# A change to a kernel

A Trainium2 kernel in Tile for eight cores. Each change is traced through the code before it is run; then its result is given, and at the end why.

## The inputs

From the reference program:

~~~python
D_MODEL = 1024
BATCH = 1
SEQ = 256
DEPTH = 2
GLA_HEADS = 4
GLA_KEY = D_MODEL // 2
GLA_VAL = D_MODEL
GLA_DK = GLA_KEY // GLA_HEADS
GLA_DV = GLA_VAL // GLA_HEADS
GLA_GATE_RANK = 16
GLA_TAU = 16.0
GLA_CHUNK = 64
GLA_SPLITS = (GLA_KEY, GLA_KEY, GLA_VAL, GLA_VAL, GLA_GATE_RANK)
GLA_COLS = 2 * GLA_KEY + 2 * GLA_VAL + GLA_GATE_RANK
RWKV_DIM = D_MODEL // 2
RWKV_HEAD = 64
RWKV_HEADS = RWKV_DIM // RWKV_HEAD
RWKV_DECAY_RANK = 64
RWKV_A_RANK = 64
RWKV_G_RANK = 128
RWKV_SPLITS = (RWKV_DIM, RWKV_DECAY_RANK, RWKV_DIM, RWKV_DIM, RWKV_A_RANK, RWKV_G_RANK)
RWKV_COLS = 3 * RWKV_DIM + RWKV_DECAY_RANK + RWKV_A_RANK + RWKV_G_RANK
RWKV_LN_EPS = 64e-5
N_IN = GLA_COLS + RWKV_COLS + 2 * D_MODEL
FFN_DIM = ((8 * D_MODEL // 3 + 255) // 256) * 256
N_EXPERTS = 8
MOE_TOP_K = 2
MOE_FFN = 7 * D_MODEL // 2
N_DENSE = (DEPTH + 1) // 2
N_MOE = DEPTH // 2
NORM_EPS = 1e-6
kernel_name = 'hybrid_gla_rwkv7_moe_adaln'
~~~

The reference program's inputs, by name, type and shape, before any split over the cores:

~~~text
x: bfloat16 [1, 256, 1024]
c: bfloat16 [1, 1024]
w_ada: bfloat16 [2, 1024, 6144]
b_ada: bfloat16 [2, 6144]
ln1_g: bfloat16 [2, 1024]
ln2_g: bfloat16 [2, 1024]
w_in: bfloat16 [2, 1024, 6928]
gla_alpha_up: bfloat16 [2, 16, 512]
gla_alpha_b: bfloat16 [2, 512]
gla_norm_g: bfloat16 [2, 1024]
gla_w_o: bfloat16 [2, 1024, 1024]
rwkv_mu: bfloat16 [2, 1792]
rwkv_w0: bfloat16 [2, 512]
rwkv_w2: bfloat16 [2, 64, 512]
rwkv_a0: bfloat16 [2, 512]
rwkv_a2: bfloat16 [2, 64, 512]
rwkv_g2: bfloat16 [2, 128, 512]
rwkv_k_k: bfloat16 [2, 512]
rwkv_k_a: bfloat16 [2, 512]
rwkv_r_k: bfloat16 [2, 8, 64]
rwkv_lnx_g: bfloat16 [2, 512]
rwkv_lnx_b: bfloat16 [2, 512]
rwkv_w_o: bfloat16 [2, 512, 1024]
w_out: bfloat16 [2, 1024, 1024]
ffn_w1: bfloat16 [1, 1024, 2816]
ffn_w3: bfloat16 [1, 1024, 2816]
ffn_w2: bfloat16 [1, 2816, 1024]
moe_router: bfloat16 [1, 1024, 8]
moe_w1: bfloat16 [1, 8, 1024, 3584]
moe_w3: bfloat16 [1, 8, 1024, 3584]
moe_w2: bfloat16 [1, 8, 3584, 1024]
lnf_g: bfloat16 [1024]
~~~

## The kernel

This version passes the check below. Parts that the changes do not touch are left out, as marked.

~~~python
import math
from concourse import mybir, bass
from concourse.masks import make_identity
from concourse.kernels.custom_comms import mesh
A = mybir.AluOpType
F = mybir.ActivationFunctionType
BF = mybir.dt.bfloat16
F32 = mybir.dt.float32
HF = mybir.dt.float16
X = mybir.AxisListType.X
G8 = [list(range(8))]
ALL = ("core_a", "core_b", "hbm")
KAP = 0.5 * math.exp(-0.5)
NM = 9
H0 = 16
def input_shard_spec():
    s = {}
    for n in ("ln1_g", "ln2_g", "gla_norm_g", "rwkv_w0", "rwkv_a0", "rwkv_k_k", "rwkv_k_a", "rwkv_lnx_g", "rwkv_lnx_b"):
        s[n] = (None, ALL)
    for n in ("rwkv_w2", "rwkv_a2", "rwkv_g2", "gla_w_o", "rwkv_w_o", "w_out", "ffn_w1", "ffn_w3", "ffn_w2"):
        s[n] = (None, None, ALL)
    s["x"] = (None, None, ALL)
# ... lines 23 to 30 left out
def kernel(tc, ins, outs):
    nc = tc.nc
    V, S, P, D, Q = nc.vector, nc.scalar, nc.gpsimd, nc.sync, nc.tensor
# ... lines 34 to 38 left out
    cst = tc.sbuf_pool(name="cst", bufs=1)
# ... lines 40 to 42 left out
    with cst as cst, wts as wts, act as act, psp as psp:
        cnt = [0]
        def ps(tag="ps"):
            cnt[0] += 1
            return psp.tile([128, 512], F32, name=f"ps{cnt[0]}", tag=tag, bufs=5 if tag == "ps" else 3)
        CLS = ((64, "s64", 14), (256, "s256", 2), (512, "s512", 8), (1024, "s1k", 10), (2048, "s2k", 5), (4160, "s4k", 4))
        MCLS = ((64, "m64", 4), (256, "m256", 8), (512, "m512", 18), (1024, "m1k", 15), (1040, "mlam", 2))
        GCLS = ((256, "g256", 4), (512, "g512", 12), (1024, "g1k", 14))
        mix = [None]
        def at(shape, dt, name, bufs=1, cls=CLS):
            n = math.prod(shape[1:]) * (4 if dt == F32 else 2)
            cnt[0] += 1
            for lim, tag, b in cls:
                if n <= lim:
                    return (act if cls is CLS else mix[0]).tile(shape, dt, name=f"{name}_{cnt[0]}", tag=tag, bufs=b)
        def mt(shape, dt, name):
            return at(shape, dt, name, cls=MCLS)
        def gt(shape, dt, name):
            return at(shape, dt, name, cls=GCLS)
        with tc.manual_schedule(engines={mybir.EngineType.Activation, mybir.EngineType.PE, mybir.EngineType.Pool}):
            ident = cst.tile([128, 128], BF, name="ident")
            make_identity(nc, ident[:])
            mhalf = cst.tile([128, 2], F32, name="mhalf")
            V.memset(mhalf[:], -0.5)
            ones_f = cst.tile([128, 64], F32, name="ones_f")
            V.memset(ones_f[:], 1.0)
            identf = cst.tile([128, 128], F32, name="identf")
            V.tensor_copy(identf[:], ident[:])
            ones_b = cst.tile([128, 128], BF, name="ones_b")
            V.memset(ones_b[:], 1.0)
            zb = cst.tile([128, 128], BF, name="zb")
            V.memset(zb[:], 0.0)
            k8 = cst.tile([8, 128], BF, name="k8")
            V.memset(k8[:], 1.0 / 1024.0)
            c64 = cst.tile([64, 64], BF, name="c64")
            V.memset(c64[:], 1.0 / 64.0)
            cen = cst.tile([64, 64], BF, name="cen")
            V.tensor_tensor(out=cen[:], in0=ident[:64, :64], in1=c64[:], op=A.subtract)
            mstr = cst.tile([128, 2, 128], F32, name="mstr")
            minc = cst.tile([128, 2, 128], F32, name="minc")
            mlow = cst.tile([128, 2, 128], F32, name="mlow")
            ustr = cst.tile([128, 128], BF, name="ustr")
            smask = cst.tile([128, 256], F32, name="smask")
            eps6 = cst.tile([128, 1], F32, name="eps6")
            eps5 = cst.tile([128, 1], F32, name="eps5")
            epsl = cst.tile([128, 1], F32, name="epsl")
            iota = cst.tile([128, 256], F32, name="iota")
            pr = cst.tile([8, 8], F32, name="pr")
            prb = cst.tile([8, 8], F32, name="prb")
            sel8 = cst.tile([8, 128], BF, name="sel8")
            ones8 = cst.tile([8, 128], F32, name="ones8")
            oh = cst.tile([8, 1], F32, name="oh")
# ... lines 95 to 115 left out
            def after(x, y, sync=True):
                c = mybir.DependencyClass.Sync if sync else mybir.DependencyClass.NoSync
                tc.add_manual_dep(x.ins, y.ins.name, mybir.DependencyInfo(c, mybir.DependencyReason.DATA), reason="order")
            xtok = act.tile([128, 2, 128], BF, name="xtok")
            vrs = [cst.tile([128, 128], BF, name=f"vr{i}") for i in range(4)]
# ... lines 121 to 125 left out
            def vload(g, name, src, n, w=128, c0=0, new=True, eng=None):
                if new:
                    row[name] = (g, nrow[g])
                    nrow[g] += n
                r = row[name][1]
                (eng or P).dma_start(out=vrs[g][r:r + n, c0:c0 + w], in_=src)
            def bada(g, l, q, eng):
                vload(g, f"bada{l}", ins["b_ada"][l].rearrange("(s c) -> s c", s=6)[:, bass.ds(q * 128, 128)], 6, eng=eng)
# ... lines 134 to 138 left out
            MU = [("rk", [(0, True, 64), (576, True, 64)]), ("vw", [(1088, True, 64), (512, False, 64)]), ("ad", [(1600, False, 64)]),
                  ("gd", [(1664, False, 128)])]
            for nm, parts in MU:
                c0 = 0
                for i, (o, dyn, w) in enumerate(parts):
                    sl = bass.ds(ppid * 64 + o, w) if dyn else slice(o, o + w)
                    vload(1, "mu" + nm, ins["rwkv_mu"][:, sl], 2, w, c0, i == 0)
                    c0 += w
            for nm in ("k_k", "w0", "a0"):
                vload(1, nm, ins["rwkv_" + nm][:, :], 2, 64)
            def late_q():
                def add(name, src, w):
                    row[name] = (3, nrow[3])
                    nrow[3] += 2
                    r = row[name][1]
                    queue.append(lambda: (vrs[3][r:r + 2, 0:w], src))
                for nm in ("k_a", "lnx_g", "lnx_b"):
                    add(nm, ins["rwkv_" + nm][:, :], 64)
                add("r_k", ins["rwkv_r_k"][:, 0, :], 64)
                add("alb", ins["gla_alpha_b"][:, :], 128)
                add("gng", ins["gla_norm_g"][:, :], 128)
                add("ln2", ins["ln2_g"][:, :], 128)
            row["bada1"], row["lnf"] = (2, 0), (2, 6)
            nrow[2] = 7
            rtb = cst.tile([128, 8], BF, name="rtb")
            queue = []
            issued = []
            def pump(n, gate=None, depth=4):
                for _ in range(min(n, len(queue))):
                    dst, src = queue.pop(0)()
                    i = D.dma_start(out=dst, in_=src)
                    if issued:
                        after(i, issued[-1], False)
                    if gate is not None:
                        after(i, gate)
                        gate = None
                    if len(issued) >= depth and dst.free_size() > 128:
                        after(i, issued[-depth])
                    issued.append(i)
            wada = [None, None]
            ada_r = {}
            def ada_q(ss):
                def mk(s_):
                    def f():
                        if wada[0] is None:
                            wada[0] = wts.tile([128, 8, 2, 128], BF, name="wada0", tag="moe", bufs=NM)
                        return wada[0][:, :, s_, :], ins["w_ada"][0].rearrange("(k p) c -> p k c", p=128)[:, :, bass.ds(spid * 128 + s_ * 1024, 128)]
                    return f
                queue.extend(mk(s_) for s_ in ss)
            def ada_block_q(l, i, base, n):
                def mk(h):
                    def f():
                        if (l, i) not in ada_r:
                            ada_r[l, i] = wts.tile([128, 8, 128 * n], BF, name=f"wadr{l}{i}", tag="moe", bufs=NM)
                        return ada_r[l, i][:, 4 * h:4 * h + 4, :], ins["w_ada"][l].rearrange("(k p) c -> p k c", p=128)[:, 4 * h:4 * h + 4, bass.ds(spid * 128 * (4 if l == 0 else 6) + base, 128 * n)]
                    return f
                queue.extend([mk(0), mk(1)])
            def small_q():
                queue.append(lambda: (vrs[2][0:6, :], ins["b_ada"][1].rearrange("(s c) -> s c", s=6)[:, bass.ds(spid * 128, 128)]))
                queue.append(lambda: (vrs[2][6:7, :], ins["lnf_g"][:].unsqueeze(0)))
                queue.append(lambda: (rtb[:], ins["moe_router"][0]))
            win = [None, None]
            WCOL = {"k": (64, 3088 + 576, 64, 64), "r": (0, 3088, 64, 64), "wd": (192, 3088 + 512, 0, 64), "v": (128, 3088 + 1088, 64, 64),
# ... lines 202 to 204 left out
            WA = ("k", "r", "wd", "v", "ad", "pa", "gd")
            WB = ("ga", "gb", "pg", "vg", "kg", "q")
            def win_q(l, names):
                def mk(nm, h):
                    def f():
                        if win[l] is None:
                            win[l] = wts.tile([128, 8, 1280], BF, name=f"win{l}", tag="win")
                        d0, s0, mul, w = WCOL[nm]
                        sl = slice(s0, s0 + w) if mul == 0 else bass.ds((spid // 2) * 128 + s0, w) if mul < 0 else bass.ds(spid * mul + s0, w)
                        ks = slice(0, 8) if h is None else slice(4 * h, 4 * h + 4)
                        return win[l][:, ks, d0:d0 + w], ins["w_in"][l].rearrange("(k p) c -> p k c", p=128)[:, ks, sl]
                    return f
                for nm in names:
                    queue.extend([mk(nm, 0), mk(nm, 1)] if l == 1 and WCOL[nm][3] == 128 else [mk(nm, None)])
            lw = [{}, {}]
            LW = {"w2": ([64, 64], lambda l: ins["rwkv_w2"][l]), "a2": ([64, 64], lambda l: ins["rwkv_a2"][l]),
# ... lines 221 to 224 left out
            def lw_q(l, names):
                def mk(nm):
                    def f():
                        shp, src = LW[nm]
                        lw[l][nm] = wts.tile(shp, BF, name=f"{nm}{l}", tag=nm, bufs=1 if nm in ("wo", "rwo", "wout") else 2)
                        return lw[l][nm][:], src(l)
                    return f
                queue.extend(mk(nm) for nm in names)
            MT = [(0, 128), (128, 128), (256, 96)]
            fw = {}
            def ffn_q():
                def one(nm):
                    def f(h):
                        def g():
                            if nm not in fw:
                                fw[nm] = wts.tile([128, 8, 352], BF, name="f" + nm, tag="moe", bufs=NM)
                            return fw[nm][:, 4 * h:4 * h + 4, :], ins["ffn_" + nm][0].rearrange("(k p) c -> p k c", p=128)[:, 4 * h:4 * h + 4, :]
                        return g
                    return [f(0), f(1)]
                def two(j, m0, M):
                    def f():
                        if "w2" not in fw:
                            fw["w2"] = wts.tile([128, 3, 8, 128], BF, name="fw2", tag="moe", bufs=NM)
                        return fw["w2"][:M, j, :, :], ins["ffn_w2"][0].rearrange("(r q) c -> q r c", r=8)[m0:m0 + M]
                    return f
# ... lines 250 to 252 left out
            MSUB = 4
            def moe_src(n, fc, i):
                k0, kn = i * 8 // MSUB, 8 // MSUB
                if n == "w2":
                    src = ins["moe_w2"][0, 0][fc * 512:(fc + 1) * 512, :].rearrange("(f p) c -> p f c", p=128)
                    return slice(k0 // 2, (k0 + kn) // 2), src[:, k0 // 2:(k0 + kn) // 2, :]
                return slice(k0, k0 + kn), ins["moe_" + n][0, 0].rearrange("(k p) c -> p k c", p=128)[:, k0:k0 + kn, fc * 512:(fc + 1) * 512]
            def moe_tile(n, fc):
                shp = [128, 4, 1024] if n == "w2" else [128, 8, 512]
                nmox[0] += 1
                if NM < nmox[0] <= NM + 5:
                    return mox[0].tile(shp, BF, name=f"m{n}{fc}", tag="mox", bufs=5)
                return wts.tile(shp, BF, name=f"m{n}{fc}", tag="moe", bufs=NM)
            def moe_q(fc):
                def mk(n, i):
                    def f():
                        if (n, fc) not in mw:
                            if fc == 2 and n != "w1":
                                t = wts.tile([128, 2, 8, 512], BF, name="mwin", tag="win")
                                mw["w3", fc], mw["w2", fc] = t[:, 0, :, :], t[:, 1, :, :].rearrange("p k c -> p (k c)").rearrange("p (f c) -> p f c", f=4)
                            else:
                                mw[n, fc] = moe_tile(n, fc)[:]
                        sl, src = moe_src(n, fc, i)
                        return mw[n, fc][:, sl, :], src
                    return f
# ... lines 278 to 284 left out
            FREE = len(queue)
# ... lines 286 to 307 left out
            def columns(g):
                n = nrow[g]
                pv = ps()
                Q.matmul(pv[:, 0:n], lhsT=vrs[g][:n, :], rhs=ident[:n, :n], start=True, stop=True)
                vec = cst.tile([128, n], F32, name=f"vec{g}")
                V.tensor_copy(vec[:], pv[:, 0:n])
                hlf = cst.tile([128, n], F32, name=f"hlf{g}")
                V.tensor_scalar(out=hlf[:], in0=vec[:], scalar1=0.5, scalar2=None, op0=A.mult)
                t = {"vec": vec, "hlf": hlf}
                if g & 1:
                    t["omv"] = cst.tile([128, n], F32, name=f"omv{g}")
                    V.tensor_scalar(out=t["omv"][:], in0=vec[:], scalar1=-1.0, scalar2=1.0, op0=A.mult, op1=A.add)
                    t["omh"] = cst.tile([128, n], F32, name=f"omh{g}")
                    V.tensor_scalar(out=t["omh"][:], in0=vec[:], scalar1=-0.5, scalar2=1.0, op0=A.mult, op1=A.add)
                tabs[g] = t
            def vc(name, l=0, n=128, t="vec", a=0):
                g, r = row[name]
                return tabs[g][t][a:n, r + l:r + l + 1]
# ... lines 326 to 331 left out
            rkb = [cst.tile([64, 64], HF, name=f"rkb{l}") for l in range(2)]
            cth = cst.tile([128, 8], F32, name="cth")
            S.activation(out=cth[:], in_=tabs[0]["vec"][:, 0:8], func=F.Tanh, scale=0.5)
            cact = cst.tile([128, 8], HF, name="cact")
            V.scalar_tensor_tensor(out=cact[:], in0=cth[:], scalar=1.0, in1=tabs[0]["hlf"][:, 0:8], op0=A.add, op1=A.mult)
            mod = cst.tile([128, 2, 6], F32, name="mod")
            def adaln_first():
                for s_ in (1, 0):
                    pm = ps()
                    for k in range(8):
                        Q.matmul(pm[:, 0:1], lhsT=wada[0][:, k, s_, :], rhs=cact[:, k:k + 1], start=k == 0, stop=k == 7)
                    V.tensor_scalar(out=mod[:, 0, s_:s_ + 1], in0=pm[:, 0:1], scalar1=vc("bada0", s_), scalar2=None, op0=A.add)
            def adaln_rest(l):
                nb, s0 = (4, 2) if l == 0 else (6, 0)
                pm = ps()
                for i in range(nb):
                    t, o = (ada_r[0, 0], i) if l == 0 else (ada_r[1, i // 3], i % 3)
                    for k in range(8):
                        Q.matmul(pm[:, i:i + 1], lhsT=t[:, k, o * 128:(o + 1) * 128], rhs=cact[:, k:k + 1], start=k == 0, stop=k == 7)
                mo = cst.tile([128, nb], F32, name=f"mo{l}")
                V.tensor_copy(mo[:], pm[:, 0:nb])
                moA = cst.tile([128, 8, nb], F32, name=f"moA{l}")
                allgather(moA[:], mo[:], "R p f -> S p R f")
                g, r = row[f"bada{l}"]
                mv = moA[:].rearrange("p r s -> p (r s)").rearrange("p (s b) -> p s b", b=8)[:, :, bass.ds(vpid, 1)].rearrange("p s o -> p (s o)")
                V.tensor_tensor(out=mod[:, l, s0:6], in0=mv, in1=tabs[g]["vec"][:, r + s0:r + 6], op=A.add)
            gp = cst.tile([128, 4], F32, name="gp")
            gh = cst.tile([128, 4], F32, name="gh")
            def gains(l, i):
                s_, nm = ((1, "ln1"), (4, "ln2"))[i]
                V.scalar_tensor_tensor(out=gp[:, 2 * l + i:2 * l + i + 1], in0=mod[:, l, s_:s_ + 1], scalar=1.0, in1=vc(nm, l), op0=A.add, op1=A.mult)
            def gate_half(l):
                V.tensor_scalar(out=gh[:, 2 * l:2 * l + 1], in0=mod[:, l, 2:3], scalar1=0.5, scalar2=None, op0=A.mult)
            LN_SET, EXP_SET = "natural_log_exp_and_others", "exp_and_others"
            def allgather(dst, src, pat, sizes=None, stream=None):
                mesh.tile_mesh_allgather_device(tc, dst, src, pat, sizes, replica_groups=G8, stream=stream)
            NW = 19
            def rstd(xT, nm, nw=NW):
                sq = at([128, 256], BF, "sq", 2)
                S.activation(out=sq[:], in_=xT[:], func=F.Square)
                S.preload_act_table_set(LN_SET)
                p1 = ps()
                Q.matmul(p1[0:1, 0:256], lhsT=ones_b[:, 0:1], rhs=sq[:], start=True, stop=True)
                ss = at([1, 256], BF, "ss", 2)
                V.tensor_copy(ss[:], p1[0:1, 0:256])
                ss8 = at([8, 256], BF, "ss8", 2)
                allgather(ss8[:], ss[:], "R p f -> S (R p) f")
                warm(6)
                p2 = ps()
                Q.matmul(p2[:, 0:256], lhsT=k8[:], rhs=ss8[:], start=True, stop=True)
                warm(nw)
                lg = at([128, 256], F32, "lnms", 2)
                S.activation(out=lg[:], in_=p2[:, 0:256], func=F.Ln, bias=eps6[:, 0:1])
                rs = at([128, 256], F32, "rs", 2)
                S.activation(out=rs[:], in_=lg[:], func=F.Exp, scale=-0.5)
                return rs
            hT = [act.tile([128, 8, 272], HF, name="hT")] * 2
            for h in hT[:1]:
                V.memset(h[:, :, H0 - 1:H0], 0.0)
            def normed(l, which, nw=NW):
                i = 2 * l + which
                rs = rstd(xT_cur[0], f"{l}{which}", nw)
                xg = at([128, 256], F32, "xg", 2)
                P.tensor_scalar(out=xg[:], in0=xT_cur[0][:], scalar1=gp[:, i:i + 1], scalar2=None, op0=A.mult)
                xs = at([128, 256], F32, "xs", 2)
                V.tensor_tensor(out=xs[:], in0=xg[:], in1=rs[:], op=A.mult)
                hm = at([128, 256], HF, "hm", 2)
                sh = mod[:, l, 3 * which:3 * which + 1]
                V.tensor_scalar(out=hm[:], in0=xs[:], scalar1=sh, scalar2=None, op0=A.add)
                return xs, hm, sh
            xT_cur = [xT]
            wz = cst.tile([128, 256], BF, name="wz")
            V.memset(wz[:], 0.0)
            def warm(n):
                p = ps()
                for _ in range(n):
                    Q.matmul(p[:, 0:256], lhsT=ident[:], rhs=wz[:], start=True, stop=True)
            ts = lambda j: slice(j * 128, (j + 1) * 128)
            def halves(t):
                return t.rearrange("p (j t) -> p j t", j=2)
            def chunks(t):
                return t.rearrange("p (c t) -> p c t", t=64)
            def mixer(l):
                w, d = win[l], lw[l]
                _, hm, _ = normed(l, 0)
                h = hT[0]
                allgather(h[:, :, H0:H0 + 256], hm[:], "R p f -> S p R f")
                S.preload_act_table_set(EXP_SET)
                if l == 0:
                    late_consts()
                def proj(c0, M):
                    p = ps()
                    first = None
                    for k in range(8):
                        i = Q.matmul(p[:M, 0:257], lhsT=w[:, k, c0:c0 + M], rhs=h[:, k, H0 - 1:H0 + 256], start=k == 0, stop=k == 7)
                        first = first or i
                    return p, first
                def gproj(p, a_, c0):
                    for k in range(8):
                        i = Q.matmul(p[:, a_ * 256:a_ * 256 + 256], lhsT=w[:, k, c0:c0 + 128], rhs=h[:, k, H0:H0 + 256], start=k == 0, stop=k == 7)
                    return i
                def shift_tmp(p, nm, M):
                    t = mt([128, 256], F32, "shtmp")
                    S.activation(out=t[:M], in_=p[:M, 1:257], func=F.Identity, scale=vc("mu" + nm, l, M, "omv"))
                    return t
                def shifted(o, p, t, nm, a, b):
                    V.scalar_tensor_tensor(out=o, in0=p[a:b, 0:256], scalar=vc("mu" + nm, l, b, "vec", a), in1=t[a:b, :], op0=A.mult, op1=A.add)
                p_rk, first = proj(0, 128)
                pump(N0 if l == 0 else N3, first)
                if l == 0:
                    columns(1)
                t = shift_tmp(p_rk, "rk", 128)
                kT = mt([64, 256], F32, "kT")
                shifted(kT[:], p_rk, t, "rk", 64, 128)
                sqk = mt([64, 256], BF, "sqk")
                S.activation(out=sqk[:], in_=kT[:], func=F.Square, scale=vc("k_k", l, 64))
                rT = mt([64, 256], F32, "rT")
                p_vw, _ = proj(128, 128)
                t2 = shift_tmp(p_vw, "vw", 128)
                vw = mt([128, 256], HF, "vw")
                shifted(vw[:], p_vw, t2, "vw", 0, 128)
                vb = vw[0:64, :]
                twd = mt([64, 256], HF, "twd")
                S.activation(out=twd[:], in_=vw[64:128, :], func=F.Tanh)
                if l == 0:
                    columns(3)
                    for i in range(2):
                        V.tensor_scalar(out=rkb[i][:], in0=ones_b[:64, :64], scalar1=vc("r_k", i, 64), scalar2=None, op0=A.mult)
                p_ad, _ = proj(384, 80)
                t3 = shift_tmp(p_ad, "ad", 64)
                p_gab = ps("pg")
                gproj(p_gab, 0, 1024)
                warm(3)
                pss = ps()
                for j in range(2):
                    Q.matmul(pss[:, j:j + 1], lhsT=sqk[:, ts(j)], rhs=ones_b[:64, 0:1], start=True, stop=True)
                ssm = mt([128, 2], F32, "ssm")
                V.tensor_scalar(out=ssm[:], in0=pss[:, 0:2], scalar1=1e-24, scalar2=None, op0=A.max)
                inv = mt([128, 2], F32, "inv")
                P.tensor_tensor(out=inv[:], in0=ssm[:], in1=mhalf[:], op=A.pow)
                dgi = mt([128, 2, 128], F32, "dgi")
                pz = ps()
                Q.matmul(pz[:64, 0:256], lhsT=d["w2"][:], rhs=twd[:], start=True, stop=True)
                thw = mt([64, 256], F32, "thw")
                S.activation(out=thw[:], in_=pz[:64, 0:256], func=F.Tanh, scale=0.5, bias=vc("w0", l, 64, "hlf"))
                d1 = mt([64, 256], F32, "d1")
                V.tensor_scalar(out=d1[:], in0=thw[:], scalar1=1.0, scalar2=None, op0=A.add)
                cl = mt([64, 256], F32, "cl")
                V.tensor_tensor_scan(out=cl[:], data0=smask[:64, :], data1=d1[:], initial=0.0, op0=A.mult, op1=A.add)
                adb = mt([64, 256], HF, "adb")
                shifted(adb[:], p_ad, t3, "ad", 0, 64)
                p_gd, _ = proj(256, 128)
                pza = ps()
                Q.matmul(pza[:64, 0:256], lhsT=d["a2"][:], rhs=adb[:], start=True, stop=True)
                tha = mt([64, 256], F32, "tha")
                S.activation(out=tha[:], in_=pza[:64, 0:256], func=F.Tanh, scale=0.5, bias=vc("a0", l, 64, "hlf"))
                pab = gt([16, 256], HF, "pab")
                S.activation(out=pab[:], in_=p_ad[64:80, 1:257], func=F.Copy)
                LamX = mt([64, 4, 65], F32, "LamX")
                V.memset(LamX[:, :, 0:1], 1.0)
                Lam, Lamp = LamX[:, :, 1:65], LamX[:, :, 0:64]
                S.activation(out=Lam, in_=chunks(cl[:]), func=F.Exp, scale=-KAP)
                iLam = mt([64, 256], F32, "iLam")
                S.activation(out=iLam[:], in_=cl[:], func=F.Exp, scale=KAP)
                V.tensor_tensor(out=dgi[:], in0=identf[:].unsqueeze(1).to_broadcast([128, 2, 128]),
                                in1=inv[:].unsqueeze(2).to_broadcast([128, 2, 128]), op=A.mult)
                gproj(p_gab, 1, 1152)
                pin = ps()
                for j in range(2):
                    Q.matmul(pin[:64, ts(j)], lhsT=ones_f[:], rhs=dgi[:, j, :], start=True, stop=True)
                t4 = shift_tmp(p_gd, "gd", 128)
                kkn = mt([64, 256], F32, "kkn")
                V.scalar_tensor_tensor(out=kkn[:], in0=kT[:], scalar=vc("k_k", l, 64), in1=pin[:64, 0:256], op0=A.mult, op1=A.mult)
                AR = mt([64, 2, 2, 128], BF, "AR")
                def seg(ap):
                    return ap.rearrange("p (j c) t -> p j c t", j=2)
                def arv(a_):
                    return AR[:, :, a_, :].rearrange("p j (c t) -> p j c t", c=2)
                V.scalar_tensor_tensor(out=arv(0), in0=seg(chunks(kkn[:])), scalar=-1.0, in1=seg(Lamp), op0=A.mult, op1=A.mult)
                av = mt([64, 256], F32, "av")
                P.tensor_scalar(out=av[:], in0=tha[:], scalar1=0.5, scalar2=0.5, op0=A.mult, op1=A.add)
                ai = mt([64, 256], F32, "ai")
                P.tensor_tensor(out=ai[:], in0=av[:], in1=iLam[:], op=A.mult)
                bh = mt([64, 256], BF, "bh")
                V.tensor_tensor(out=bh[:], in0=kkn[:], in1=ai[:], op=A.mult)
                kf = mt([64, 256], F32, "kf")
                P.tensor_scalar(out=kf[:], in0=tha[:], scalar1=vc("k_a", l, 64, "hlf"), scalar2=vc("k_a", l, 64, "omh"), op0=A.mult, op1=A.add)
                kp = mt([64, 256], F32, "kp")
                P.tensor_tensor(out=kp[:], in0=kT[:], in1=kf[:], op=A.mult)
                kh = mt([64, 256], BF, "kh")
                pz2 = ps("pg")
                Q.matmul(pz2[:, 0:256], lhsT=d["aup"][:], rhs=pab[:], start=True, stop=True)
                azb = gt([128, 256], F32, "azb")
                S.activation(out=azb[:], in_=pz2[:, 0:256], func=F.Abs, bias=vc("alb", l))
                p_g = ps("pg")
                gproj(p_g, 0, 896)
                pA = ps()
                for j in range(2):
                    Q.matmul(pA[:, j * 128:(j + 1) * 128], lhsT=bh[:, ts(j)], rhs=AR[:, j, 0, :], start=True, stop=True)
                for j in range(2):
                    Q.matmul(pA[:, 256 + j * 128:384 + j * 128], lhsT=AR[:, j, 0, :], rhs=bh[:, ts(j)], start=True, stop=True)
                Y = mt([128, 2, 128], HF, "Y")
# ... lines 534 to 558 left out
                G = {}
                def g1():
                    V.scalar_tensor_tensor(out=sil[:], in0=thp[:], scalar=1.0, in1=p_g[:, 0:256], op0=A.add, op1=A.mult)
                    lz = gt([128, 256], F32, "lz")
                    S.activation(out=lz[:], in_=ez[:], func=F.Ln, bias=1.0)
                    la = gt([128, 256], F32, "la")
                    P.tensor_tensor(out=la[:], in0=mnz[:], in1=lz[:], op=A.subtract)
                    bc = gt([128, 256], F32, "bc")
                    V.tensor_tensor_scan(out=bc[:], data0=smask[:], data1=la[:], initial=0.0, op0=A.mult, op1=A.add)
                    G["bc"] = bc
                def g2():
# ... lines 570 to 575 left out
                    kd = gt([128, 256], BF, "kd")
                    ebl = chunks(eb[:])[:, :, 63:64].to_broadcast([128, 4, 64])
                    P.tensor_tensor(out=chunks(kd[:]), in0=chunks(ke[:]), in1=ebl, op=A.mult)
                    qe = gt([128, 256], BF, "qe")
# ... lines 580 to 595 left out
                def g4(n):
# ... lines 597 to 604 left out
                    if n == 0:
                        V.tensor_copy(gn[:], pkv)
                    else:
                        V.scalar_tensor_tensor(out=gn[:], in0=G["gS"][:], scalar=G["eb"][:, n * 64 + 63:n * 64 + 64], in1=pkv, op0=A.mult, op1=A.add)
                    G["gS"] = gn
# ... lines 610 to 612 left out
                def g5():
                    sqo = gt([128, 256], BF, "sqo")
                    pO = ps("pg")
                    for j in range(2):
                        Q.matmul(pO[:, ts(j)], lhsT=G["vk"][:, j, :], rhs=G["att"][:, j, :], start=True, stop=False)
                        for hf_ in range(2):
                            n = 2 * j + hf_
                            if n:
                                Q.matmul(pO[:, n * 64:n * 64 + 64], lhsT=G[n][:], rhs=G["qe"][:, n * 64:n * 64 + 64], start=False, stop=hf_ == 1)
                    G["pO"], G["sqo"] = pO, sqo
                def g5b():
                    pO, sqo = G["pO"], G["sqo"]
                    S.activation(out=sqo[:], in_=pO[:, 0:256], func=F.Square)
                    po1 = ps("pg")
                    Q.matmul(po1[0:1, 0:256], lhsT=ones_b[:, 0:1], rhs=sqo[:], start=True, stop=True)
                    sso = gt([1, 256], BF, "sso")
                    V.tensor_copy(sso[:], po1[0:1, 0:256])
                    sso8 = gt([8, 256], BF, "sso8")
                    allgather(sso8[:], sso[:], "R p f -> S (R p) f")
                    og = gt([128, 256], F32, "og")
                    V.scalar_tensor_tensor(out=og[:], in0=pO[:, 0:256], scalar=vc("gng", l, 128, "hlf"), in1=sil[:], op0=A.mult, op1=A.mult)
                    G.update(og=og, sso8=sso8)
                def g6():
# ... lines 636 to 644 left out
                    uaA = at([128, 8, 256], HF, "uaA")
                    allgather(uaA[:], ua[:], "R (q k) t -> S (R q) k t", {"q": 16})
                    G["uaA"] = uaA
                LamL = Lam[:, :, 63:64].to_broadcast([64, 4, 64])
                bbar = mt([64, 256], BF, "bbar")
                kbar = mt([64, 256], BF, "kbar")
                P.tensor_tensor(out=chunks(bbar[:]), in0=chunks(bh[:]), in1=LamL, op=A.mult)
                P.tensor_tensor(out=chunks(kbar[:]), in0=chunks(kh[:]), in1=LamL, op=A.mult)
                E = {}
                def e1():
                    pg_ = ps()
                    Q.matmul(pg_[:64, 0:256], lhsT=d["g2"][:], rhs=sg[:], start=True, stop=True)
                    E["gT"] = mt([64, 256], F32, "gT")
                    S.activation(out=E["gT"][:], in_=pg_[:64, 0:256], func=F.Copy)
                    pbk = ps()
                    for j in range(2):
                        Q.matmul(pbk[:, j * 128:j * 128 + 64], lhsT=bbar[:, ts(j)], rhs=ident[:64, :64], start=True, stop=True)
                        Q.matmul(pbk[:, j * 128 + 64:j * 128 + 128], lhsT=kbar[:, ts(j)], rhs=ident[:64, :64], start=True, stop=True)
                    BK = mt([128, 2, 2, 64], HF, "BK")
                    S.activation(out=BK[:].rearrange("p j a t -> p (j a t)"), in_=pbk[:, 0:256], func=F.Copy)
                    E["BK"] = BK
                def e2():
                    pA2 = ps()
                    for j in range(2):
                        Q.matmul(pA2[:, ts(j)], lhsT=bh[:, ts(j)], rhs=AR[:, j, 1, :], start=True, stop=True)
                        Q.matmul(pA2[:, 256 + j * 128:384 + j * 128], lhsT=kh[:, ts(j)], rhs=AR[:, j, 1, :], start=True, stop=True)
                    E["RbT"] = mt([128, 2, 128], HF, "RbT")
                    V.tensor_tensor(out=E["RbT"][:], in0=halves(pA2[:, 0:256]), in1=minc[:], op=A.mult)
                    E["RkT"] = mt([128, 2, 128], HF, "RkT")
                    V.tensor_tensor(out=E["RkT"][:], in0=halves(pA2[:, 256:512]), in1=minc[:], op=A.mult)
                def e3():
                    pbn = ps()
                    Q.matmul(pbn[:64, 0:256], lhsT=rkb[l][:], rhs=rkk[:], start=True, stop=True)
                    bon = mt([64, 256], F32, "bon")
                    V.tensor_tensor(out=bon[:], in0=pbn[:64, 0:256], in1=vb, op=A.mult)
                    E["bl"] = mt([64, 256], F32, "bl")
                    P.tensor_scalar(out=E["bl"][:], in0=bon[:], scalar1=vc("lnx_b", l, 64), scalar2=None, op0=A.add)
                def e0():
                    V.tensor_tensor(out=AkT[:], in0=halves(pK[:, 0:256]), in1=mstr[:], op=A.mult)
                    pR = ps()
                    for j in range(2):
                        Q.matmul(pR[:, j * 128:j * 128 + 64], lhsT=AR[:, j, 0, :], rhs=ident[:64, :64], start=True, stop=True)
                        Q.matmul(pR[:, j * 128 + 64:j * 128 + 128], lhsT=AkT[:, j, :], rhs=Vc[:, j, :], start=True, stop=True)
                    R = mt([128, 256], HF, "R")
                    S.activation(out=R[:], in_=pR[:, 0:256], func=F.Copy)
                    E["R"] = R
                def e6():
                    S.activation(out=thg[:], in_=gdT[:], func=F.Tanh, scale=0.5)
                    S.activation(out=thp[:], in_=p_g[:, 0:256], func=F.Tanh, scale=0.5)
                    S.preload_act_table_set(LN_SET)
                    P.tensor_scalar(out=sg[:], in0=thg[:], scalar1=0.5, scalar2=0.5, op0=A.mult, op1=A.add)
                def e7():
                    S.activation(out=vgT[:], in_=p_g[:, 256:512], func=F.Copy)
                    if l == 0:
                        pump(N0W)
                rkk = mt([64, 256], HF, "rkk")
                def e5():
                    shifted(rT[:], p_rk, t, "rk", 0, 64)
                    V.tensor_tensor(out=arv(1), in0=seg(chunks(rT[:])), in1=seg(Lam), op=A.mult)
                    P.tensor_tensor(out=rkk[:], in0=rT[:], in1=kp[:], op=A.mult)
                YX = [(Y, Xm)]
# ... lines 706 to 719 left out
                def apply(i):
                    pr_ = ps()
                    for j in range(2):
                        Q.matmul(pr_[:, ts(j)], lhsT=YX[i][0][:, j, :], rhs=E["R"][:, ts(j)], start=True, stop=True)
                    Rn = mt([128, 256], HF, "R")
                    V.tensor_tensor(out=Rn[:], in0=pr_[:, 0:256], in1=E["R"][:], op=A.add)
                    E["R"] = Rn
# ... lines 727 to 763 left out
                R = E["R"]
# ... lines 765 to 776 left out
                    if n:
                        Q.matmul(pH[n % 2][:64, j * 128 + 64:j * 128 + 128], lhsT=Rv[sl, j, 0, :], rhs=BK[sl, j, 0, :], start=True, stop=True)
                Sb = [None] * 4
                Sb[1] = mt([64, 64], HF, "Sb")
                S.activation(out=Sb[1][:], in_=pH[0][:64, 0:64], func=F.Copy)
                Gm = mt([64, 2, 64], HF, "Gm")
                Hs = mt([64, 2, 64], F32, "Hs")
                for n in (1, 2):
                    o = 128 * (n // 2)
                    V.scalar_tensor_tensor(out=Gm[:, n - 1, :], in0=identf[:64, :64], scalar=Lam[:, n, 63:64],
                                           in1=pH[n % 2][:64, o + 64:o + 128], op0=A.mult, op1=A.add)
                    S.activation(out=Hs[:, n - 1, :], in_=pH[n % 2][:64, o:o + 64], func=F.Copy)
                e3()
                for n in range(3):
                    g4(n)
                Qm = mt([64, 2, 128], HF, "Qm")
                V.tensor_tensor(out=Qm[:], in0=halves(pQ[:64, 0:256]), in1=AR[:, :, 1, :], op=A.add)
                for n in range(1, 3):
                    pS = ps()
                    Q.matmul(pS[:64, 0:64], lhsT=Gm[:, n - 1, :], rhs=Sb[n][:], start=True, stop=True)
                    Sb[n + 1] = mt([64, 64], HF, "Sb")
                    V.tensor_tensor(out=Sb[n + 1][:], in0=pS[:64, 0:64], in1=Hs[:, n - 1, :], op=A.add)
                sqy = mt([64, 256], BF, "sqy")
                pY = ps()
                for j in range(2):
                    Q.matmul(pY[:64, ts(j)], lhsT=Rv[:, j, 1, :], rhs=RbT[:, j, :], start=True, stop=False)
                    Q.matmul(pY[:64, ts(j)], lhsT=Vc[:, j, :], rhs=RkT[:, j, :], start=False, stop=False)
                    for hf_ in range(2):
                        n = 2 * j + hf_
                        if n:
                            Q.matmul(pY[:64, n * 64:n * 64 + 64], lhsT=Sb[n][:], rhs=Qm[:, j, hf_ * 64:hf_ * 64 + 64], start=False, stop=hf_ == 1)
                g5()
                g5b()
                S.activation(out=sqy[:], in_=pY[:64, 0:256], func=F.Square)
                pvr = ps()
                Q.matmul(pvr[:64, 0:256], lhsT=c64[:], rhs=sqy[:], start=True, stop=True)
                lnv = mt([64, 256], F32, "lnv")
                S.activation(out=lnv[:], in_=pvr[:64, 0:256], func=F.Ln, bias=epsl[:64, 0:1])
                rsd = mt([64, 256], F32, "rsd")
                S.activation(out=rsd[:], in_=lnv[:], func=F.Exp, scale=-0.5)
                y1 = mt([64, 256], F32, "y1")
                V.scalar_tensor_tensor(out=y1[:], in0=pY[:64, 0:256], scalar=vc("lnx_g", l, 64), in1=rsd[:], op0=A.mult, op1=A.mult)
                y2 = mt([64, 256], F32, "y2")
                V.tensor_tensor(out=y2[:], in0=y1[:], in1=E["bl"][:], op=A.add)
                ub = mt([64, 256], HF, "ub")
                V.tensor_tensor(out=ub[:], in0=y2[:], in1=E["gT"][:], op=A.mult)
                ubA = at([128, 4, 256], HF, "ubA")
                allgather(ubA[:], ub[:], "R (q k) t -> S (R q) k t", {"q": 16}, "b")
                g6()
                uaA = G["uaA"]
                pump(N1 if l == 0 else 2 * MSUB, None, 2)
                pyb = ps()
                for k in range(4):
                    Q.matmul(pyb[:, 0:256], lhsT=d["rwo"][:, k, :], rhs=ubA[:, k, :], start=k == 0, stop=k == 3)
                mb = mt([128, 256], F32, "mb")
                V.scalar_tensor_tensor(out=mb[:], in0=tgb[:], scalar=1.0, in1=pyb[:, 0:256], op0=A.add, op1=A.mult)
                warm(13)
                pya = ps()
                for k in range(8):
                    Q.matmul(pya[:, 0:256], lhsT=d["wo"][:, k, :], rhs=uaA[:, k, :], start=k == 0, stop=k == 7)
                ma = mt([128, 256], F32, "ma")
                V.scalar_tensor_tensor(out=ma[:], in0=tga[:], scalar=1.0, in1=pya[:, 0:256], op0=A.add, op1=A.mult)
                mg = mt([128, 256], HF, "mg")
                V.tensor_tensor(out=mg[:], in0=ma[:], in1=mb[:], op=A.add)
                mgA = at([128, 8, 256], HF, "mgA")
                allgather(mgA[:], mg[:], "R (q k) t -> S (R q) k t", {"q": 16})
                warm(24)
                pxo = ps()
                for k in range(8):
                    Q.matmul(pxo[:, 0:256], lhsT=d["wout"][:, k, :], rhs=mgA[:, k, :], start=k == 0, stop=k == 7)
                xn = at([128, 256], F32, "xT", 2)
                V.scalar_tensor_tensor(out=xn[:], in0=pxo[:, 0:256], scalar=gh[:, 2 * l:2 * l + 1], in1=xT_cur[0][:], op0=A.mult, op1=A.add)
                xT_cur[0] = xn
            rtf = cst.tile([128, 8], F32, name="rtf")
            shb = cst.tile([128, 128], F32, name="shb")
            shA = cst.tile([128, 8], F32, name="shA")
            shr = cst.tile([128, 8], F32, name="shr")
            def ffn(l):
                _, hm, _ = normed(l, 1)
                h = hT[1]
                allgather(h[:, :, H0:H0 + 256], hm[:], "R p f -> S p R f")
                S.preload_act_table_set(EXP_SET)
                acs = []
                first = None
                for j, (m0, M) in enumerate(MT):
                    p1, p3 = ps(), ps()
                    for pp, nm in ((p1, "w1"), (p3, "w3")):
                        for k in range(8):
                            i = Q.matmul(pp[:M, 0:256], lhsT=fw[nm][:, k, m0:m0 + M], rhs=h[:, k, H0:H0 + 256], start=k == 0, stop=k == 7)
                            first = first or i
                    if j == 0:
                        pump(N2, None, 2)
                    th = at([128, 256], F32, "fth", 2)
                    S.activation(out=th[:M], in_=p1[:M, 0:256], func=F.Tanh, scale=0.5)
                    u = at([128, 256], F32, "fu", 2)
                    V.scalar_tensor_tensor(out=u[:M], in0=th[:M], scalar=1.0, in1=p1[:M, 0:256], op0=A.add, op1=A.mult)
                    a = at([128, 256], HF, "fa", 3)
                    V.scalar_tensor_tensor(out=a[:M], in0=p3[:M, 0:256], scalar=0.5, in1=u[:M], op0=A.mult, op1=A.mult)
                    aA = at([128, 8, 256], HF, f"faA{j}")
                    allgather(aA[:M], a[:M], "R p f -> S p R f", None, "b" if j == 1 else None)
                    acs.append(aA)
                columns(2)
                adaln_rest(1)
                V.tensor_copy(rtf[:], rtb[:])
                V.tensor_scalar(out=shb[:], in0=mod[:, 1, 3:4].to_broadcast([128, 128]), scalar1=1.0, scalar2=None, op0=A.mult)
                allgather(shA[:].unsqueeze(2), shb[:, 0:1], "R p f -> S p R f", None, "b")
                gains(1, 0)
                gains(1, 1)
                gate_half(1)
                psr = ps()
                Q.matmul(psr[:, 0:8], lhsT=shb[:], rhs=rtf[:], start=True, stop=True)
                V.tensor_copy(shr[:], psr[:, 0:8])
                pump(N4, None, 2)
                warm(8)
                p = ps()
                for j, (m0, M) in enumerate(MT):
                    for k in range(8):
                        Q.matmul(p[:, 0:256], lhsT=fw["w2"][:M, j, k, :], rhs=acs[j][:M, k, :], start=j == 0 and k == 0, stop=j == 2 and k == 7)
                xn = at([128, 256], F32, "xT", 2)
                V.scalar_tensor_tensor(out=xn[:], in0=p[:, 0:256], scalar=mod[:, l, 5:6], in1=xT_cur[0][:], op0=A.mult, op1=A.add)
                xT_cur[0] = xn
            W = 256
            def moe(l):
                i3 = 2 * l + 1
                sq = at([128, 256], BF, "sq", 2)
                S.activation(out=sq[:], in_=xT_cur[0][:], func=F.Square)
                S.preload_act_table_set(LN_SET)
                xg = at([128, 256], F32, "xg", 2)
                V.tensor_scalar(out=xg[:], in0=xT_cur[0][:], scalar1=gp[:, i3:i3 + 1], scalar2=None, op0=A.mult)
                hm = at([128, 256], HF, "hm", 2)
                V.tensor_copy(hm[:], xg[:])
                pl = ps()
                for t in range(2):
                    Q.matmul(pl[:, 16 + t:17 + t], lhsT=sq[:, t * 128:(t + 1) * 128], rhs=ones_b[:, 0:1], start=True, stop=True)
                for t in range(2):
                    Q.matmul(pl[:, t * 8:(t + 1) * 8], lhsT=xg[:, t * 128:(t + 1) * 128], rhs=rtf[:], start=True, stop=True)
                lgp = at([128, 26], F32, "lgp")
                V.tensor_copy(lgp[:, 18:26], shr[:])
                V.tensor_copy(lgp[:, 0:18], pl[:, 0:18])
                lgA = at([128, 8, 26], F32, "lgA")
                allgather(lgA[:], lgp[:], "R p f -> S p R f")
                pt = ps()
                for t in range(2):
                    Q.matmul(pt[:, t * 128:(t + 1) * 128], lhsT=hm[:, t * 128:(t + 1) * 128], rhs=ident[:], start=True, stop=True)
                hk = at([128, 2, 128], HF, "hk")
                V.tensor_copy(hk[:].rearrange("p t d -> p (t d)"), pt[:, 0:256])
                hkA = at([128, 8, 256], HF, "hkA")
                allgather(hkA[:], hk[:].rearrange("p t d -> p (t d)"), "R p f -> S p R f", None, "b")
                pb = [ps() for _ in range(4)]
                def clear(b_):
                    S.activation(out=halves(b_[:]), in_=wz[:].unsqueeze(1).to_broadcast([128, 2, 256]), func=F.Copy)
                clear(pb[0])
                clear(pb[1])
                warm(8)
                lgr = at([128, 26], F32, "lgr")
                V.tensor_reduce(out=lgr[:], in_=lgA[:].rearrange("p r e -> p e r"), axis=X, op=A.add)
                lnm = at([128, 2], F32, "lnm")
                S.activation(out=lnm[:], in_=lgr[:, 16:18], func=F.Ln, scale=1.0 / 1024.0, bias=eps6[:, 0:1])
                rst = at([128, 2], F32, "rst")
                S.activation(out=rst[:], in_=lnm[:], func=F.Exp, scale=-0.5)
                lg = at([128, 16], F32, "lg")
                mx = at([128, 2, 8], F32, "mx")
                for t in range(2):
                    V.scalar_tensor_tensor(out=lg[:, t * 8:(t + 1) * 8], in0=lgr[:, t * 8:(t + 1) * 8], scalar=rst[:, t:t + 1], in1=lgr[:, 18:26], op0=A.mult, op1=A.add)
                    V.max(out=mx[:, t, :], in_=lg[:, t * 8:(t + 1) * 8])
                le = at([128, 2], F32, "le")
                V.tensor_copy(le[:], lg[:].rearrange("p (t e) -> p t e", t=2)[:, :, bass.ds(vpid, 1)].rearrange("p t o -> p (t o)"))
                m1 = mx[:, :, 0:1].rearrange("p t o -> p (t o)")
                m2 = mx[:, :, 1:2].rearrange("p t o -> p (t o)")
                dd = at([128, 2, 2], F32, "dd")
                V.tensor_tensor(out=dd[:, 0, :], in0=m2, in1=m1, op=A.subtract)
                V.tensor_tensor(out=dd[:, 1, :], in0=le[:], in1=m1, op=A.subtract)
                sel = at([128, 2], F32, "sel")
                V.tensor_tensor(out=sel[:], in0=le[:], in1=m2, op=A.is_ge)
                selb = at([128, 2], BF, "selb")
                V.tensor_copy(selb[:], sel[:])
                pp0, pp1 = ps("pg"), ps("pg")
                Q.matmul(pp0[:, 0:1], lhsT=ustr[:], rhs=selb[:, 0:1], start=True, stop=True)
                Q.matmul(pp1[:, 0:1], lhsT=ones_b[:], rhs=selb[:, 0:1], start=True, stop=False)
                Q.matmul(pp1[:, 0:1], lhsT=ustr[:], rhs=selb[:, 1:2], start=False, stop=True)
                pos = at([128, 2], F32, "pos")
                V.tensor_copy(pos[:, 0:1], pp0[:, 0:1])
                V.tensor_copy(pos[:, 1:2], pp1[:, 0:1])
                pc = ps("pg")
                for t in range(2):
# ... lines 962 to 983 left out
                PW = at([128, 2, 256], BF, "PW")
# ... lines 985 to 987 left out
                for q4 in range(4):
# ... lines 989 to 993 left out
                    for kk in range(2):
                        k = q4 * 2 + kk
                        if kk == 0:
                            S.activation(out=heT[:, k, :], in_=pg[:, kk * W:(kk + 1) * W], func=F.Identity, bias=shA[:, k:k + 1])
                        else:
                            V.tensor_scalar(out=heT[:, k, :], in0=pg[:, kk * W:(kk + 1) * W], scalar1=shA[:, k:k + 1], scalar2=None, op0=A.add)
                pump(len(queue), i)
                ppt = ps("pg")
# ... lines 1002 to 1004 left out
                PT = at([128, 2, 256], BF, "PT")
# ... lines 1006 to 1010 left out
                def down(prev):
                    fc, acs, wt2 = prev
                    order = [(ft, m) for ft in range(4) for m in range(8)] if fc < 6 else [(ft, m) for m in range(8) for ft in range(4)]
                    for ft, m in order:
                        Q.matmul(py[m // 2][:, (m % 2) * W:(m % 2) * W + W].shape_from_register(sreg), lhsT=wt2[:, ft, m * 128:(m + 1) * 128],
                                 rhs=acs[ft // 2][:, ft % 2, :].shape_from_register(sreg), start=fc == 0 and ft == 0 and m % 2 == 0, stop=fc == 6 and ft == 3 and m % 2 == 1)
# ... lines 1017 to 1041 left out
                for q4 in range(4):
                    dst = yT[:, 2 * q4:2 * q4 + 2, :].rearrange("p m s -> p (m s)")
                    if q4 % 2 == 0:
                        S.activation(out=dst, in_=py[q4][:], func=F.Copy)
                    else:
                        V.tensor_copy(dst, py[q4][:])
                for q4 in range(4):
# ... lines 1049 to 1053 left out
                    if q4 % 2 == 0:
                        S.activation(out=dst, in_=src, func=F.Copy)
                    else:
                        V.tensor_copy(dst, src)
                for q2 in range(4):
# ... lines 1059 to 1064 left out
                    if q2 % 2 == 0:
                        V.tensor_copy(dst, po[:])
                    else:
                        S.activation(out=dst, in_=po[:], func=F.Copy)
                got = at([128, 8, 256], HF, "got")
# ... lines 1070 to 1073 left out
                xn = at([128, 256], F32, "xT", 2)
                V.scalar_tensor_tensor(out=xn[:], in0=px[:, 0:256], scalar=mod[:, l, 5:6], in1=xT_cur[0][:], op0=A.mult, op1=A.add)
                xT_cur[0] = xn
            mixpool = tc.sbuf_pool(name="mix", bufs=1)
# ... lines 1078 to 1103 left out
            ykA = at([128, 8, 130], F32, "ykA")
            allgather(ykA[:], yk[:], "R p f -> S p R f")
            sfs = at([128, 2], F32, "sfs")
            V.tensor_reduce(out=sfs[:], in_=ykA[:, :, 128:130].rearrange("p r t -> p t r"), axis=X, op=A.add)
# ... lines 1108 to 1111 left out
            for t in range(2):
# ... lines 1113 to 1115 left out
                if t == 0:
                    V.tensor_scalar(out=dst, in0=src, scalar1=rf[:, t:t + 1], scalar2=None, op0=A.mult)
                else:
                    S.activation(out=dst[:, 0:4, :], in_=src[:, 0:4, :], func=F.Copy, scale=rf[:, t:t + 1])
                    V.tensor_scalar(out=dst[:, 4:8, :], in0=src[:, 4:8, :], scalar1=rf[:, t:t + 1], scalar2=None, op0=A.mult)
                (D if t == 0 else S).dma_start(out=out[0, t * 128:(t + 1) * 128, :], in_=ob[:])
~~~

## The check

Each version is built for the chip and then run in the instruction-level simulator with its race detector on. The run must end, and the outputs must be finite and agree with the reference within bounds. A version can fail by a data race, a semaphore race, a deadlock, NaN or inf, wrong values, a read of memory that it has not written, or a refusal by the build. The simulator fills memory that was never written with NaN and refuses most reads of bytes that still belong to an earlier tile. Tile gives a tile its slot at its first write; tiles of one tag take their slots in the order in which the code first writes them, while other ready work may be reordered; a deadlock over slots is found when the kernel is built. The race detector takes semaphore waits and drains, with what follows from them, as order. Queue order serves between TensorE's matmuls and transposes, except in the row-tile case below; on another engine it does not order a compute instruction's write after an earlier compute instruction's read, whatever the distance. It also counts as data races, when nothing orders them, two engines on one PSUM bank and 32-partition quadrant, reads included; two matmuls from different row tiles of one tiling mode into one bank and quadrant; and two Pool instructions in which different Q7 cores both read or both write the same 16 partitions, the cores being counted from each operand's start partition. A wait on an engine's compute instruction covers its earlier compute instructions. Most reads of SBUF or PSUM bytes last written under another tensor's name are refused, padding included.

## Change 1, to the kernel above

~~~diff
--- before.py
+++ after.py
@@ -411,6 +411,17 @@
                 return t.rearrange("p (j t) -> p j t", j=2)
             def chunks(t):
                 return t.rearrange("p (c t) -> p c t", t=64)
+            rtf = cst.tile([128, 8], F32, name="rtf")
+            shb = cst.tile([128, 128], F32, name="shb")
+            shA = cst.tile([128, 8], F32, name="shA")
+            shr = cst.tile([128, 8], F32, name="shr")
+            def shift_terms():
+                V.tensor_copy(rtf[:], rtb[:])
+                V.tensor_scalar(out=shb[:], in0=mod[:, 1, 3:4].to_broadcast([128, 128]), scalar1=1.0, scalar2=None, op0=A.mult)
+                allgather(shA[:].unsqueeze(2), shb[:, 0:1], "R p f -> S p R f")
+                psr = ps()
+                Q.matmul(psr[:, 0:8], lhsT=shb[:], rhs=rtf[:], start=True, stop=True)
+                V.tensor_copy(shr[:], psr[:, 0:8])
             def mixer(l):
                 w, d = win[l], lw[l]
                 _, hm, _ = normed(l, 0)
@@ -453,6 +464,8 @@
                 vb = vw[0:64, :]
                 twd = mt([64, 256], HF, "twd")
                 S.activation(out=twd[:], in_=vw[64:128, :], func=F.Tanh)
+                if l == 1:
+                    shift_terms()
                 if l == 0:
                     columns(3)
                     for i in range(2):
@@ -847,10 +860,6 @@
                 xn = at([128, 256], F32, "xT", 2)
                 V.scalar_tensor_tensor(out=xn[:], in0=pxo[:, 0:256], scalar=gh[:, 2 * l:2 * l + 1], in1=xT_cur[0][:], op0=A.mult, op1=A.add)
                 xT_cur[0] = xn
-            rtf = cst.tile([128, 8], F32, name="rtf")
-            shb = cst.tile([128, 128], F32, name="shb")
-            shA = cst.tile([128, 8], F32, name="shA")
-            shr = cst.tile([128, 8], F32, name="shr")
             def ffn(l):
                 _, hm, _ = normed(l, 1)
                 h = hT[1]
@@ -877,15 +886,9 @@
                     acs.append(aA)
                 columns(2)
                 adaln_rest(1)
-                V.tensor_copy(rtf[:], rtb[:])
-                V.tensor_scalar(out=shb[:], in0=mod[:, 1, 3:4].to_broadcast([128, 128]), scalar1=1.0, scalar2=None, op0=A.mult)
-                allgather(shA[:].unsqueeze(2), shb[:, 0:1], "R p f -> S p R f", None, "b")
                 gains(1, 0)
                 gains(1, 1)
                 gate_half(1)
-                psr = ps()
-                Q.matmul(psr[:, 0:8], lhsT=shb[:], rhs=rtf[:], start=True, stop=True)
-                V.tensor_copy(shr[:], psr[:, 0:8])
                 pump(N4, None, 2)
                 warm(8)
                 p = ps()
~~~

### Trace

1. Hunks in order.
 - Hunk 1: `rtf`, `shb`, `shA`, `shr` (cst, F32) are declared before `mixer`. A new `shift_terms()` holds two V writes, one allgather, one matmul into a `ps()` tile (tag "ps", 5 slots) and a V copy. The gather drops `None, "b"`, so it moves to the default stream.
 - Hunk 2: `mixer` calls `shift_terms()` when `l == 1`, after `twd` and before `p_ad`.
 - Hunk 3: the four declarations above `ffn` go away.
 - Hunk 4: the same work leaves `ffn`, between `adaln_rest(1)` and `pump(N4, None, 2)`.

2. Are the names bound at the call? `rtb`, `mod`, `allgather` and `ps` are all defined above `shift_terms`. `moe` still reads `rtf`, `shr` and `shA` from the enclosing function. The four cst tiles keep shape and name: 32 + 512 + 32 + 32 bytes per partition, moved and not added. No space question arises.

3. Is `mod[:, 1, 3:4]` written before `shb` reads it? With l = 1, `adaln_rest(1)` has nb = 6, s0 = 0, and `out=mod[:, l, s0:6]` writes columns 0..5. It stays in `ffn`, the dense layer's feed-forward. `mixer(1)` itself needs `gp` from `gains(1, 0)`, computed from the same `mod`. So the write comes earlier in the code, and Tile tracks the read after write.

4. Is `rtb` loaded? Its load is queued by `small_q`, and `pump` traces it when it pops it. The old read stood in `ffn` before `pump(N4, ...)`; the new one stands later, so every load traced before the old read is also before the new one. Nothing printed writes `rtb` again.

5. Consumers: the first reads are in `moe(1)`: `rhs=rtf[:]` in the logits, `V.tensor_copy(lgp[:, 18:26], shr[:])`, and `bias=shA[:, k:k + 1]`. No printed line in `ffn` or `mixer(1)` after the old place reads them. All reads follow the new writes.

6. Matmul legality: `lhsT=shb[:]` is [128,128] F32 and `rhs=rtf[:]` [128,8] F32, giving pv [128,8], 32 bytes in one 2 KiB bank. `start=True, stop=True` makes it a single group, which per the Trainium skill's PSUM page clears and overwrites its bank. No other group is open in that tile.

7. Can the extra "ps" tile starve five slots? Layer 1 now writes p_rk, p_vw, psr, p_ad, the warm tile, pss, pz. p_rk stays live until `e5`'s `shifted(rT[:], p_rk, ...)`. At psr the live tiles are at most p_rk, p_vw and the leftovers of `normed`, whose readers are earlier. psr is freed by `V.tensor_copy(shr[:], ...)`, which needs only that matmul. Layer 0 already puts `pv = ps()` of `columns(3)` at this very point, and `columns(1)` besides, so this order is a subset of one that builds.

8. Does PE order produce a cycle? PE is manually scheduled, so psr's matmul blocks p_ad until `shb` and `rtf` exist. Both are V writes depending on `mod` and `rtb` alone, neither of which waits on a later matmul. The matmul does not read `shA`, so it does not need the gather's result.

9. The gather: `shb[:, 0:1]` is [128,1] and the destination [128,8,1], as before. On the default stream it now follows the `h` gather and precedes the `sso8` gather; every core traces the same order. Could the shared stream deadlock? Its source depends on data finished in `ffn`, not on the later `sso8`. Default-stream gathers such as `ss8` then `h` already follow each other. `shA` is gathered into once, so no earlier reader is overrun. The stream's internal semaphores are not printed, and the Trainium skill does not say how that helper allots them.

10. Removed block: it closed no wait that others used; `pump(N4, None, 2)` takes no gate from it. PE neighbours there become `adaln_rest(1)`'s matmuls and `warm(8)`. The remaining stream "b" gathers, `ubA`, `faA1` and `hkA`, keep their mutual order on all cores.

11. Values: the same formula on the same inputs, F32 throughout; `shr` and `shA` match the old ones.

12. Weighing: no fault followed. The riskiest new access is psr's slot amid the live p_rk, closed by `columns(3)` holding the same place in layer 0. A residual doubt is the stream change inside the unseen helper. The forecast is a pass.

Verdict before the run: it passes the check (chance of passing: 86 in 100).

### Result

The version passed the check.

## Why change 1 passed

A near version read memory that it had not written, or went out of bounds:

~~~text
concourse.bass_interp.WorkerFailure: Worker process crashed during simulation: 1 (exit code 1), 2 (exit code 1), 3 (exit code 1), 4 (exit code 1), 5 (exit code 1), 6 (exit code 1), 7 (exit code 1), 8 (exit code 1)
Worker 1 raised RuntimeError: Attempt to read data for sbuf tensor rkb0_217 (id: 44) accessed memory that's uninitialized
(The other workers' errors are in this exception's `raised`, and on stderr.)
~~~

From that version to this one:

~~~diff
--- before.py
+++ after.py
@@ -465,8 +465,8 @@
                 twd = mt([64, 256], HF, "twd")
                 S.activation(out=twd[:], in_=vw[64:128, :], func=F.Tanh)
+                if l == 1:
+                    shift_terms()
                 if l == 0:
                     columns(3)
-                else:
-                    shift_terms()
                     for i in range(2):
                         V.tensor_scalar(out=rkb[i][:], in0=ones_b[:64, :64], scalar1=vc("r_k", i, 64), scalar2=None, op0=A.mult)
~~~

The change could most easily have broken at the insertion point in `mixer`, beside the layer-0 block that builds `rkb`. This version gives `shift_terms()` its own `if l == 1:` and leaves `if l == 0:` owning both `columns(3)` and the `for i in range(2):` loop. So the loop runs once, in layer 0, and its two `V.tensor_scalar(out=rkb[i][:], ...)` writes fill both entries before `e3` uses `lhsT=rkb[l][:]`.

In the near version an `else:` stood between `columns(3)` and the loop, so the loop fell into the layer-1 arm. `mixer(0)` then reached `rkb[0]` in `e3` with nothing written; the message names `rkb0_217` as uninitialized, which fits.

The moved work itself holds by data order: `mod[:, 1, 3:4]` is written by `adaln_rest(1)` in `ffn`, before `mixer(1)`, and the printed readers of `rtf`, `shr` and `shA` stand in `moe`, apart from the matmul in `shift_terms` itself, which reads `rtf` right after its write. The rule that decides is in the code (which arm owns the writes); the check's refusal of unwritten reads is what exposed the near version.

On a chip. No chip run of this version is shown, and a pass in the simulator leaves that open.

The trace in hindsight. The forecast was right. Steps 3 to 5 carry the moved work: writes of `mod` and `rtb` precede, later reads follow in `moe`. Step 5 is false in placing the first read of `rtf` in `moe(1)`: the matmul into `psr` reads it first, inside `shift_terms`, after its write. The trace never asked whether the inserted `if` leaves the `rkb` loop under `l == 0`, the nearest hazard. Step 6 is false in "giving pv [128,8]": the tile is `psr`. It is also false in "clears and overwrites its bank": by the Trainium skill's PSUM page such a matmul clears the written-bits of the bank in the quadrants it writes, and overwrites only its own output elements. Step 7 is loose in "this order is a subset of one that builds": that holds for the count and order of slots, but layer 1 has `psr` where layer 0 has the `columns(3)` tile, with different producers, so it is an analogous order. Step 9 rests on the unprinted mesh helper; the pass settles its stream doubt for the simulator. Slot order in step 7 is likewise settled by the build.

To carry over. When a call is inserted beside a conditional block, check which arm each following indented line belongs to, and that every tile written there is still written before its first read in each layer.
